# A change to a kernel

A Trainium2 kernel in raw Bass. Each change is traced through the code before it is run; then its result is given, and at the end why.

## The inputs

From the reference program:

~~~python
D_MODEL = 1024
BATCH = 1
SEQ = 1024
DEPTH = 1
DEC_BATCH = 8
DEC_SEQ = 8
PAST_LEN = 256
PAGE_SIZE = 128
HEAD_DIM = 64
N_HEADS = D_MODEL // HEAD_DIM
H_A = (3 * N_HEADS) // 8
G_B = N_HEADS // 4
H_C = N_HEADS - H_A - G_B
W_A = H_A * HEAD_DIM
W_B = G_B * HEAD_DIM
W_C = H_C * HEAD_DIM
MIX_WIDTH = W_A + W_B + W_C
GDN_CONV = 4
GDN_CHUNK = 64
CHUNK = 128
FOX_QBLOCK = 128
D_FF = 2816
FFN_CONV = 3
N_IN = 4 * W_A + 2 * H_A + 2 * W_B + 3 * W_C + H_C
EPS = 1e-6
NEG_INF = -1e30
kernel_name = 'hymba_gdn_gmlp_fox_convffn_step'
~~~

The reference program's inputs, by name, type and shape:

~~~text
x_prompt: float32 [1, 1024, 1024]
x_sample: float32 [8, 8, 1024]
state_gdn_conv: float32 [1, 8, 3, 1152]
state_gdn_S: float32 [1, 8, 6, 64, 64]
cache_fox_k: float32 [1, 20, 128, 6, 64]
cache_fox_v: float32 [1, 20, 128, 6, 64]
cache_fox_logf: float32 [1, 20, 128, 6]
state_ffn_conv: float32 [1, 8, 2, 5632]
page_table: int32 [8, 2]
c_prompt: float32 [1, 1024]
c_sample: float32 [8, 1024]
w_ada: float32 [1, 1024, 6144]
b_ada: float32 [1, 6144]
g_pre_mix: float32 [1, 1024]
g_post_mix: float32 [1, 1024]
g_pre_ffn: float32 [1, 1024]
g_post_ffn: float32 [1, 1024]
w_in: float32 [1, 1024, 3218]
w_out: float32 [1, 1024, 1024]
gdn_conv_w: float32 [1, 4, 1152]
gdn_A_log: float32 [1, 6]
gdn_dt_bias: float32 [1, 6]
gdn_norm_g: float32 [1, 64]
chunk_ln_g: float32 [1, 256]
chunk_ln_b: float32 [1, 256]
chunk_w_s: float32 [1, 4, 128, 128]
chunk_b_s: float32 [1, 4, 128]
fox_f_bias: float32 [1, 6]
w_up: float32 [1, 1024, 5632]
ffn_conv_w: float32 [1, 3, 5632]
w_down: float32 [1, 2816, 1024]
~~~

## The kernel

This version passes the check below. Parts that the changes do not touch are left out, as marked.

~~~python
import math
from contextlib import ExitStack
import concourse.bass as bass
import numpy as np
from concourse import mybir
F32 = mybir.dt.float32
BF16 = mybir.dt.bfloat16
F32R = mybir.dt.float32r
I32 = mybir.dt.int32
ACT = mybir.ActivationFunctionType
ALU = mybir.AluOpType
AX = mybir.AxisListType
P = 128
D = 1024
KD = D // P
# ... lines 16 to 30 left out
KF = D_FF // P
# ... lines 32 to 135 left out
    def __init__(self, eng, sem, base=0):
        self.eng, self.sem, self.base, self.n = eng, sem, base, 0
    def link(self, ins, K=None):
# ... lines 139 to 147 left out
    for sem, n in waits:
# ... lines 149 to 151 left out
        eng.wait_ge(sem, n)
def stage_semaphores(nc, own):
    taken = []
    def clear():
        nc.clear_and_free_semaphores(taken)
        nc.all_engine_barrier()
    own.callback(clear)
    def sem(name, ahead=0):
        taken.append(nc.alloc_semaphore(name=name))
        if ahead:
            nc.sync.sem_inc(taken[-1], ahead)
        return taken[-1]
    return sem
def flat(ap):
    return ap.rearrange("p a n -> p (a n)")
class Kernel:
    pass
def gain_shift(dve, K, n, psx, out, rows):
    if rows == P:
        for k in range(KD):
            last = dve.tensor_scalar(out[:, k, 0:P], psx[:, k, :], K.gain[:, n, k, 0:1], K.shift[:, n, k, 0:1],
                                     ALU.mult, ALU.add)
        return [last]
    steps = []
    for k in range(0, KD, 4):
        o = out[:, k:k + 4, 0:NSAMP].rearrange("p k (b s) -> p k b s", s=SSEQ)
        x = psx[:, k:k + 4, 0:NSAMP].rearrange("p k (b s) -> p k b s", s=SSEQ)
        for kk in range(4):
            g = K.gain[:, n, k + kk, 1:NSEQ].unsqueeze(2).broadcast_to([P, NBATCH, SSEQ])
            steps.append((o[:, kk], x[:, kk], g, ALU.mult))
    for k in range(KD):
        o = out[:, k, 0:NSAMP].rearrange("p (b s) -> p b s", s=SSEQ)
        s = K.shift[:, n, k, 1:NSEQ].unsqueeze(2).broadcast_to([P, NBATCH, SSEQ])
        steps.append((o, o, s, ALU.add))
    return steps
def token_projection(nc, ctx, K):
    with ExitStack() as own:
        sem = stage_semaphores(nc, own)
        sb = lambda n, s, d=F32: own.enter_context(nc.sbuf_tensor(n, s, d))
        NTT = NT + 1
        ROWS = [P] * NT + [NSAMP]
        STEPS = 3 * NTT
        FIRST = 4
        LATE = {2 + 3 * n: FIRST + n for n in range(NGRP - FIRST)}
        TURNED = (0, 1, 2, 3, 6, 7, 8, 9)
        LAST_TURNED = {g: sum(x < g for x in TURNED) for g in range(NGRP)}
        HALVES = 3
        wa = sb("wa", [P, HALVES, 4, 512])
        bT = sb("mod_bT", [P, 6 * KD])
        br = sb("mod_br", [NSEQ, 2, 512])
        cT = sb("cT", [P, KD, NSEQ])
        cs = sb("cs", [P, KD, 32])
        part = sb("mod_part", [P, 2, 512])
        mr = sb("mod_row", [NSEQ, 2, 512])
        modT = sb("modT", [P, 6 * KD, NSEQ])
        raw = K.w_raw
        wA = sb("tp_wA", [P, 2, KD, 512], F32R)
        wB = sb("tp_wB", [P, 2, KD, 384], F32R)
        xt = sb("tp_xt", [P, 2, D])
        junk = sb("tp_junk", [P, D], BF16)
        hs = sb("tp_hs", [P, KD, P])
        uv = sb("tp_uv", [P, 2, 2 * W_B])
        gb = sb("tp_gate", [P, 2, W_A])
        ob = sb("tp_ob", [P, 2, W_B])
        vs = sb("tp_vs", [P, 2, W_C])
        ss = sb("tp_ss", [P, 2, 4])
        mhalf = sb("tp_mhalf", [P, 1])
        st = sb("tp_st", [P, 6])
        mv = sb("tp_mv", [P, 4])
        gn = sb("tp_gn", [P, HD])
        lng = sb("tp_lng", [P, W_B])
        lnb = sb("tp_lnb", [P, W_B])
        wsT = sb("tp_wsT", [P, G_B, P])
        wsT8 = sb("tp_wsT8", [NSAMP, G_B, NSAMP])
        bs = sb("tp_bs", [P, 2, G_B])
        psX = own.enter_context(nc.psum_tensor("tp_psX", [P, KD, P], F32))
        psZ = [own.enter_context(nc.psum_tensor(f"tp_psZ{i}", [P, 512], F32)) for i in range(2)]
        psM = own.enter_context(nc.psum_tensor("tp_psM", [P, 512], F32))
        psP = own.enter_context(nc.psum_tensor("tp_psP", [P, 512], F32))
        psC = own.enter_context(nc.psum_tensor("tp_psC", [P, 512], F32))
# ... lines 232 to 239 stand in the diff
        ln_chain, ln_var, ln_v, ln_r, vln_set, mix_mm, ob_chain, ob_set, gate_set, half_set, ws_set, cv_out = (
            sem("tp_" + n) for n in "ln_chain ln_var ln_v ln_r vln_set mix_mm ob_chain ob_set gate_set half_set ws_set cv_out".split())
        block = own.enter_context(nc.Block())
        def cols(t):
            return slice(t * P, t * P + ROWS[t])
        def weights(s):
            return (wA, wB, wA)[s][:, :, :, 0:TM_PARTS[s][1]]
        @block.sync
        def _(sp):
            def x_load(t):
                after(sp, x_turned, t - 1)
                sp.dma_start(xt[0:ROWS[t], t % 2], K.x[cols(t)]).then_inc(x_in[t % 2], 16)
            def wa_load(g):
                if g not in TURNED:
                    after(sp, comb_out, g - 1)
                    sp.dma_start(br[:, g % 2], K.b_ada[g:g + 1].broadcast_to([NSEQ, 512])).then_inc(br_in[g % 2], 16)
                for half in range(2):
                    x = 2 * g + half
                    after(sp, mod_mm, x - HALVES + 1)
                    sp.dma_start(wa[:, x % HALVES], K.w_ada[g, :, 4 * half:4 * half + 4]).then_inc(wa_in[x % HALVES], 16)
            def raw_load(r):
                s, i = r // 4, r % 4
                c0, n = TM_PARTS[s]
                if r >= 2:
                    sp.wait_ge(wlo_d, min(4, r - 1))
                    after(sp, wlo_p, r - 5)
                sp.dma_start(raw[:, r % 2, :, 0:n], K.w_tm_d[:, 2 * i:2 * i + 2, c0:c0 + n]).then_inc(raw_in[r % 2], 16)
            def v_store(t):
                sp.wait_ge(z_out, 2 * NTT + t + 1)
                sp.dma_start(K.v_out[cols(t)], vs[0:ROWS[t], t % 2]).then_inc(v_out[t % 2], 16)
                sp.dma_start(K.scr_v[cols(t)], vs[0:ROWS[t], t % 2]).then_inc(v_out[t % 2], 16)
            sp.dma_start(cT[:], K.cT).then_inc(c_in, 16)
            wa_load(0)
# ... lines 273 to 279 stand in the diff
            raw_load(0)
            raw_load(1)
            x_load(2)
            for dst, src in ((gn[:], K.gn_d.broadcast_to([P, HD])), (lng[:], K.lng_d.broadcast_to([P, W_B])),
                             (lnb[:], K.lnb_d.broadcast_to([P, W_B])), (wsT[:], K.wsT_d), (wsT8[:], K.wsT8_d),
                             (bs[:], K.bs_d)):
# ... lines 286 to 297 stand in the diff
                if s == 1 and t in (0, 1, 2, 3):
                    raw_load(8 + t)
                if k in LATE:
                    g = LATE[k]
                    if g + 1 < NGRP:
                        wa_load(g + 1)
                if k - 2 in LATE and LATE[k - 2] not in TURNED:
                    g = LATE[k - 2]
                    sp.wait_ge(comb_out, g + 1)
                    sp.dma_start(K.scr[:, g * 512:(g + 1) * 512], mr[:, g % 2]).then_inc(scr_out[g % 2], 16)
                u = k - 3
                if 0 <= u < NTT:
                    sp.wait_ge(ob_set, u + 1)
                    sp.dma_start(K.scr_tok[cols(u), W_A:W_A + W_B], ob[0:ROWS[u], u % 2]).then_inc(ob_out[u % 2], 16)
                if k == STEPS - 4:
                    sp.wait_ge(wlo_d, 4)
                    sp.wait_ge(wlo_p, 7)
                    sp.dma_start(flat(raw[:, 0]), K.w_fm_d[0].rearrange("p k n -> p (k n)")).then_inc(K.w_fm_in, 16)
                if u == NT:
                    sp.dma_start(K.chunk_v, uv[0:NSAMP, NT % 2, W_B:2 * W_B]).then_inc(cv_out, 16)
                u = k - 1 - NTT
                if 0 <= u < NTT:
                    sp.wait_ge(gate_set, u + 1)
                    sp.dma_start(K.scr_tok[cols(u), 0:W_A], gb[0:ROWS[u], u % 2]).then_inc(gate_out[u % 2], 16)
                if k - 1 >= 2 * NTT:
                    v_store(k - 1 - 2 * NTT)
            v_store(NT)
            sp.wait_ge(cv_out, 16)
            for k in range(2):
                n = (NT + 2 - k) // 2
                sp.wait_ge(ob_out[k], 16 * n)
                sp.wait_ge(gate_out[k], 16 * n)
                sp.wait_ge(v_out[k], 32 * n)
                sp.wait_ge(scr_out[k], 32)
        @block.gpsimd
        def _(pool):
            pool.memset(mhalf[:], -0.5).then_inc(half_set, 1)
            pool.memset(cs[:], 0.0).then_inc(cs_clear, 1)
            pool.wait_ge(half_set, 1)
            def norm(t):
                n = ROWS[t]
                pool.wait_ge(sumsq, t + 1)
                pool.tensor_scalar(ss[0:n, t % 2, 1:2], ss[0:n, t % 2, 0:1], 1.0 / D, EPS, ALU.mult, ALU.add).then_inc(ms_set, 1)
                pool.wait_ge(ms_set, t + 1)
                pool.tensor_tensor(ss[0:n, t % 2, 2:3], ss[0:n, t % 2, 1:2], mhalf[0:n], ALU.pow).then_inc(r_set, 1)
            def tril():
                pool.wait_ge(small_in, 96)
                pool.wait_ge(K.cst_in, 32)
                pool.tensor_tensor(wsT[:], wsT[:], K.tri.unsqueeze(1).broadcast_to([P, G_B, P]), ALU.mult).then_inc(ws_set, 1)
                pool.tensor_tensor(wsT8[:], wsT8[:], K.tri8.unsqueeze(1).broadcast_to([NSAMP, G_B, NSAMP]), ALU.mult)\
                    .then_inc(ws_set, 1)
            def lo(t):
                pool.wait_ge(hi_set, t + 1)
                pool.tensor_tensor(K.h_lo[:, :, cols(t)], hs[:, :, 0:ROWS[t]], K.h_hi[:, :, cols(t)], ALU.subtract).then_inc(lo_set, 1)
            def spread(t):
                n = ROWS[t]
                pool.wait_ge(ln_var, t + 1)
                pool.tensor_scalar(mv[0:n, 2:3], mv[0:n, 1:2], EPS, None, ALU.add).then_inc(ln_v, 1)
                pool.wait_ge(ln_v, t + 1)
                pool.tensor_tensor(mv[0:n, 3:4], mv[0:n, 2:3], mhalf[0:n], ALU.pow).then_inc(ln_r, 1)
            def split(r):
                s, i = r // 4, r % 4
                n = TM_PARTS[s][1]
                pool.wait_ge(whi_set, r + 1)
                pool.tensor_tensor(weights(s)[:, 1, 2 * i:2 * i + 2], raw[:, r % 2, :, 0:n], weights(s)[:, 0, 2 * i:2 * i + 2],
                                   ALU.subtract).then_inc(wlo_p, 1)
            norm(0)
            norm(1)
# ... lines 366 to 380 stand in the diff
        def _(pe):
            def turn(t):
                n = ROWS[t]
                pe.wait_ge(xn_set, t + 1)
                after(pe, h_set, t)
                for kk in range(KD):
                    last = pe.transpose(psX[:, kk, 0:n], xt[0:n, t % 2, kk * P:(kk + 1) * P], K.ident[0:n, 0:n])
                last.then_inc(x_turned, 1)
            def project(g):
                for half in range(2):
                    x = 2 * g + half
                    pe.wait_ge(wa_in[x % HALVES], 16 * (x // HALVES + 1))
                    if half == 0:
                        after(pe, part_set, g)
                    for q in range(4):
                        last = pe.matmul(psP[32 * q:32 * q + 32, :], cs[:, 4 * half + q, :], wa[:, x % HALVES, q, :], start=(half == 0),
                                         stop=(half == 1))
                    last.then_inc(mod_mm, 1)
            def combine(g):
                pe.wait_ge(part_set, g + 1)
                after(pe, comb_out, g)
                pick = K.cst[:, C_SEL9:C_SEL9 + NSEQ]
                if g in TURNED:
                    for c in range(4):
                        last = pe.matmul(psC[:, c * NSEQ:(c + 1) * NSEQ], part[:, g % 2, c * P:(c + 1) * P], pick, start=True, stop=True)
                else:
                    last = pe.matmul(psC[0:NSEQ, :], pick, part[:, g % 2, :], start=True, stop=True)
                last.then_inc(comb_mm, 1)
            def gemm(k):
                s, t = k // NTT, k % NTT
                n, w = TM_PARTS[s][1], weights(s)
                if s == 0:
# ... lines 413 to 418 stand in the diff
                        else:
                            pe.wait_ge(wlo_p, 4 * (s - 1) + kk // 2 + 1)
                    for m, (h, x) in enumerate(((K.h_hi, 0), (K.h_hi, 1), (K.h_lo, 0))):
                        last = pe.matmul(psZ[k % 2][0:ROWS[t], 0:n], h[:, kk, cols(t)], w[:, x, kk, :],
                                         start=(kk == 0 and m == 0), stop=(kk == KD - 1 and m == 2))
                last.then_inc(z_mm, 1)
            def mix(t):
                n = ROWS[t]
                if t == 0:
                    pe.wait_ge(ws_set, 2)
                pe.wait_ge(vln_set, t + 1)
                after(pe, ob_set, t)
                for g in range(G_B):
                    w = wsT[:, g, :] if n == P else wsT8[:, g, :]
                    last = pe.matmul(psM[0:n, g * HD:(g + 1) * HD], w, uv[0:n, t % 2, W_B + g * HD:W_B + (g + 1) * HD],
                                     start=True, stop=True)
                last.then_inc(mix_mm, 1)
            pe.wait_ge(c_silu, 1)
            project(0)
            pe.wait_ge(K.cst_in, 32)
            turn(0)
            for g in range(1, FIRST):
                project(g)
                combine(g - 1)
            combine(FIRST - 1)
            turn(1)
            for k in range(STEPS):
# ... lines 446 to 453 stand in the diff
                    project(LATE[k])
                if k - 1 in LATE:
# ... lines 456 to 462 stand in the diff
                n = ROWS[t]
                act.wait_ge(x_in[t % 2], 16 * (t // 2 + 1))
                act.activation(junk[0:n], xt[0:n, t % 2], ACT.Square, accum_out=ss[0:n, t % 2, 0:1]).then_inc(sumsq, 1)
                act.wait_ge(r_set, t + 1)
                act.activation(xt[0:n, t % 2], xt[0:n, t % 2], ACT.Copy, scale=ss[0:n, t % 2, 2:3]).then_inc(xn_set, 1)
            def collect(g):
                act.wait_ge(mod_mm, 2 * g + 2)
                after(act, comb_mm, g - 1)
                act.activation(part[:, g % 2], psP[:], ACT.Copy).then_inc(part_set, 1)
            def split(r):
                s, i = r // 4, r % 4
                n = TM_PARTS[s][1]
                act.wait_ge(raw_in[r % 2], 16 * (r // 2 + 1))
                if s == 2:
                    act.wait_ge(z_mm, NTT)
                act.activation(weights(s)[:, 0, 2 * i:2 * i + 2], raw[:, r % 2, :, 0:n], ACT.Copy).then_inc(whi_set, 1)
            def hi(t):
                act.wait_ge(h_set, t + 1)
                act.activation(K.h_hi[:, :, cols(t)], hs[:, :, 0:ROWS[t]], ACT.Copy).then_inc(hi_set, 1)
            def result(k):
                s, t = k // NTT, k % NTT
                n, z = ROWS[t], psZ[k % 2][0:ROWS[t], 0:TM_PARTS[s][1]]
                act.wait_ge(z_mm, k + 1)
                if s == 0:
                    after(act, ob_set, t - 1)
                    act.activation(uv[0:n, t % 2], z, ACT.Gelu_apprx_tanh).then_inc(z_out, 1)
                elif s == 1:
                    after(act, gate_out[t % 2], 16 * (t // 2))
                    act.activation(gb[0:n, t % 2], z, ACT.Silu).then_inc(z_out, 1)
                else:
                    after(act, v_out[t % 2], 32 * (t // 2))
                    act.activation(vs[0:n, t % 2], z, ACT.Copy).then_inc(z_out, 1)
            norm(0)
            norm(1)
            for g in range(FIRST):
                collect(g)
            split(0)
            split(1)
            hi(0)
            norm(2)
# ... lines 503 to 516 stand in the diff
        @block.vector
        def _(dve):
            ln = Chain(dve, ln_chain)
            oc = Chain(dve, ob_chain)
            def take(g):
                dve.wait_ge(comb_mm, g + 1)
                if g in TURNED:
                    dve.tensor_tensor(modT[:, 4 * g:4 * g + 4, :], psC[:, 0:4 * NSEQ].rearrange("p (c n) -> p c n", c=4),
                                      bT[:, 4 * g:4 * g + 4].unsqueeze(2).broadcast_to([P, 4, NSEQ]), ALU.add).then_inc(comb_out, 1)
                else:
                    if g >= 10:
                        dve.wait_ge(scr_out[g % 2], 16)
                    dve.wait_ge(br_in[g % 2], 16 * (1 if g < 10 else 2))
                    dve.tensor_tensor(mr[:, g % 2], psC[0:NSEQ, :], br[:, g % 2], ALU.add).then_inc(comb_out, 1)
            def split(r):
                s, i = r // 4, r % 4
                n = TM_PARTS[s][1]
                dve.wait_ge(whi_set, r + 1)
                dve.tensor_tensor(weights(s)[:, 1, 2 * i:2 * i + 2], raw[:, r % 2, :, 0:n], weights(s)[:, 0, 2 * i:2 * i + 2],
                                  ALU.subtract).then_inc(wlo_d, 1)
            def gains(n):
                shift, scale = ((0, 1), (3, 4))[n]
                dve.wait_ge(comb_out, (4, 10)[n])
                dve.wait_ge(K.cst_in, 32)
                dve.scalar_tensor_tensor(K.gain[:, n], modT[:, scale * KD:(scale + 1) * KD, :], 1.0,
                                         K.gpre[:, n, :].unsqueeze(2).broadcast_to([P, KD, NSEQ]), ALU.add, ALU.mult).then_inc(g_done, 1)
                dve.tensor_copy(K.shift[:, n], modT[:, shift * KD:(shift + 1) * KD, :]).then_inc(g_done, 1)
                dve.wait_ge(g_done, 2 * n + 2)
            def h(t):
                dve.wait_ge(x_turned, t + 1)
                after(dve, lo_set, t)
                made = gain_shift(dve, K, 0, psX, hs, ROWS[t])
                if t < NT:
                    made[0].then_inc(h_set, 1)
                else:
                    chain = Chain(dve, h_chain)
                    for n, (o, a, b, op) in enumerate(made):
                        ins = dve.tensor_tensor(o, a, b, op)
                        if n == len(made) // 2 - 1:
                            chain.link(ins)
                    ins.then_inc(h_set, 1)
            def moments(t):
                n = ROWS[t]
                dve.wait_ge(z_out, t + 1)
                ln.link(dve.bn_stats(st[0:n], uv[0:n, t % 2, W_B:2 * W_B]))
                dve.bn_aggr(mv[0:n, 0:2], st[0:n]).then_inc(ln_var, 1)
            def layernorm(t):
                n = ROWS[t]
                v = uv[0:n, t % 2, W_B:2 * W_B]
                dve.wait_ge(ln_r, t + 1)
                if t == 0:
                    dve.wait_ge(small_in, 96)
                ln.link(dve.tensor_scalar(v, v, mv[0:n, 0:1], mv[0:n, 3:4], ALU.subtract, ALU.mult))
                ln.link(dve.tensor_tensor(v, v, lng[0:n], ALU.mult))
                dve.tensor_tensor(v, v, lnb[0:n], ALU.add).then_inc(vln_set, 1)
            def gated(t):
                n = ROWS[t]
                o = ob[0:n, t % 2]
                b = bs[0:n, 0 if n == P else 1, :].unsqueeze(2).broadcast_to([n, G_B, HD])
                after(dve, ob_out[t % 2], 16 * (t // 2))
                dve.wait_ge(mix_mm, t + 1)
                oc.link(dve.tensor_tensor(o.rearrange("p (g d) -> p g d", g=G_B),
                                          psM[0:n, 0:W_B].rearrange("p (g d) -> p g d", g=G_B), b, ALU.add))
                dve.tensor_tensor(o, o, uv[0:n, t % 2, 0:W_B], ALU.mult).then_inc(ob_set, 1)
            def gate(t):
                n = ROWS[t]
# ... lines 583 to 591 stand in the diff
            split(1)
            h(1)
            split(2)
            split(3)
            for k in range(STEPS):
                if 1 <= k <= NTT:
                    moments(k - 1)
                if k + 2 < NTT:
                    h(k + 2)
                if 1 <= k <= NTT:
                    layernorm(k - 1)
                if 2 <= k <= NTT + 1:
                    gated(k - 2)
                if k - 1 in LATE:
                    take(LATE[k - 1])
                    if LATE[k - 1] == 9:
                        gains(1)
                if k - 1 >= NTT and k - 1 < 2 * NTT:
                    gate(k - 1 - NTT)
def feature_projection(nc, ctx, K):
    with ExitStack() as own:
        sem = stage_semaphores(nc, own)
        sb = lambda n, s, d=F32: own.enter_context(nc.sbuf_tensor(n, s, d))
        RING = 2
        wf = sb("fp_w", [P, RING, KD, P])
        w_hi = sb("fp_whi", [P, RING, KD, P], F32R)
        w_lo = sb("fp_wlo", [P, RING, KD, P], F32R)
        zp = sb("fp_zp", [P, 2, TAPS_A - 1 + SEQ])
        zs = sb("fp_zs", [P, 2, NBATCH, TAPS_A - 1 + SSEQ])
        yb = sb("fp_y", [P, 3, TOK])
        sq = sb("fp_sq", [P, PAIRS, TOK])
        rb = sb("fp_r", [32 * PAIRS, TOK])
        prev = sb("fp_prev", [P, FT_A, NBATCH, TAPS_A - 1])
        cw = sb("fp_cw", [P, FT_A, TAPS_A])
        pst = sb("fp_pst", [P, FT_A, TAPS_A - 1])
        sst = sb("fp_sst", [P, FT_A, NBATCH, TAPS_A - 1])
        bias = sb("fp_bias", [P, 2])
        nexpA = sb("fp_nexpA", [P, 1])
        reset = sb("fp_reset", [P, TOK])
        ln = reset[0:2 * H_A]
        rowx = sb("fp_rowx", [P, TOK])
        rowe = sb("fp_rowe", [P, TOK])
        logf = sb("fp_logf", [P, TOK])
        ps = [own.enter_context(nc.psum_tensor(f"fp_ps{i}", [P, 3, 512], F32)) for i in range(2)]
        psR = own.enter_context(nc.psum_tensor("fp_psR", [P, 512], F32))
        psN = own.enter_context(nc.psum_tensor("fp_psN", [P, 512], F32))
        w_in = [sem(f"fp_w_in{k}") for k in range(RING)]
        small_in, fm_mm, fm_out, halo_set = sem("fp_small_in"), sem("fm_mm"), sem("fm_out"), sem("halo_set")
        conv_chain, conv_set, silu_set, st_copied, st_out = (sem("conv_chain"), sem("conv_set"), sem("silu_set"),
                                                             sem("st_copied"), sem("st_out"))
        zero_set, row_act, row_dve, row_mm, row_tm, fin = (sem("zero_set"), sem("row_act"), sem("row_dve"), sem("row_mm"),
                                                           sem("row_tm"), sem("fp_fin"))
        sq_set, n_mm, r_set = sem("fp_sq_set"), sem("fp_n_mm"), sem("fp_r_set")
        r_out, w_hi_set, w_lo_set, v_in = sem("fp_r_out"), sem("fp_w_hi_set"), sem("fp_w_lo_set"), sem("fp_v_in")
        ln_set, row_in = sem("fp_ln_set"), sem("fp_row_in")
        q_out = [sem(f"fp_q_out{k}") for k in range(3)]
        k_out = sem("k_out")
        NQK = 2 * PAIRS
        PIECES = ((0, 512), (512, 512), (SEQ, NSAMP))
        N_BANK = (psN, psR, psN)
        block = own.enter_context(nc.Block())
        @block.sync
        def _(sp):
            sp.dma_start(wf[:, 1], K.w_fm_d[1]).then_inc(w_in[1], 16)
            for dst, src in ((prev[:], K.gprev_d), (cw[:], K.gconv_d), (bias[:], K.bias_d), (reset[32:32 + H_A], K.reset_d[0:H_A]),
                             (reset[64:64 + H_A], K.reset_d[H_A:])):
                sp.dma_start(dst, src).then_inc(small_in, 16)
            sp.dma_start(K.vx[:, 0:NT], K.scr_v[0:SEQ].rearrange("(t p) n -> p t n", p=P)).then_inc(v_in, 16)
            sp.dma_start(K.vx[0:NSAMP, NT], K.scr_v[SEQ:TOK]).then_inc(v_in, 16)
            for i in range(FT):
                if i + RING < FT:
                    if i:
                        sp.wait_ge(w_lo_set, i + 1)
                    sp.dma_start(wf[:, i % RING], K.w_fm_d[i + RING]).then_inc(w_in[i % RING], 16)
                if i == 1:
                    sp.wait_ge(row_dve, 10)
                    sp.dma_start(K.rows[R_LNB:R_LNB + H_A], logf[0:H_A]).then_inc(row_in, 16)
                    sp.dma_start(K.logf_out, logf[64:64 + H_C]).then_inc(k_out, 16)
                    sp.dma_start(K.scr_nd, K.rows[64:64 + H_C, 0:SEQ]).then_inc(k_out, 16)
                a = i - 3
# ... lines 672 to 695 left out
        def _(pe):
            def norm(g, p):
                c, w = PIECES[p]
                if p < 2:
                    pe.wait_ge(sq_set, PAIRS * (g + 1))
                    after(pe, r_set, 3 * g)
                else:
                    pe.wait_ge(r_set, 3 * g + 1)
                for j in range(PAIRS):
                    last = pe.matmul(N_BANK[p][32 * j:32 * j + 32, 0:w], K.cst[:, C_HALF:C_HALF + 32], sq[:, j, c:c + w],
                                     start=True, stop=True)
                last.then_inc(n_mm, 1)
            def turn(t):
                n = P if t < NT else NSAMP
                after(pe, row_tm, t - 1)
                pe.matmul((psR, psN)[t % 2][0:n, 0:5 * H_A], K.rows[:, t * P:t * P + n], K.cst[:, C_COMB:C_COMB + 5 * H_A],
                          start=True, stop=True).then_inc(row_mm, 1)
            for i in range(FT):
# ... lines 714 to 718 left out
                for kk in range(KD):
# ... lines 720 to 723 left out
                    if g is not None and kk == KD - 1:
                        norm(g, 0)
                        norm(g, 1)
                    if 0 <= t <= NT and kk == 1:
# ... lines 728 to 731 left out
                        turn(t)
                    if 0 <= t < NT and kk == 5:
                        turn(t + 1)
                pe.wait_ge(w_lo_set, i + 1)
                for kk in range(KD):
                    if g is not None and kk == KD // 2:
                        norm(g, 2)
# ... lines 739 to 741 left out
            turn(NT)
# ... lines 743 to 750 left out
        def _(pool):
# ... lines 752 to 756 left out
            pool.wait_ge(small_in, 80)
            def split(i):
                pool.wait_ge(w_hi_set, i + 1)
                after(pool, fm_mm, i - 1)
                pool.tensor_tensor(w_lo[:, i % 2], K.w_fm_raw if i == 0 else wf[:, i % 2], w_hi[:, i % 2], ALU.subtract)\
                    .then_inc(w_lo_set, 1)
# ... lines 763 to 775 left out
        def _(act):
            act.wait_ge(zero_set, 3)
            def split(i):
                if i == 0:
                    act.wait_ge(K.w_fm_in, 16)
                else:
                    act.wait_ge(w_in[i % 2], 16 * (i // 2 + i % 2))
                after(act, fm_mm, i - 1)
                act.activation(w_hi[:, i % 2], K.w_fm_raw if i == 0 else wf[:, i % 2], ACT.Copy).then_inc(w_hi_set, 1)
# ... lines 785 to 805 left out
            act.wait_ge(small_in, 80)
# ... lines 807 to 846 left out
        def _(dve):
            dve.wait_ge(small_in, 80)
# ... lines 849 to 870 left out
            def norm(g):
                after(dve, r_out, 16 * PAIRS * g)
                for p, (c, w) in enumerate(PIECES):
                    dve.wait_ge(n_mm, 3 * g + p + 1)
                    dve.tensor_scalar(rb[:, c:c + w], N_BANK[p][0:32 * PAIRS, 0:w], EPS, 1.0 if g else float(HD), ALU.add, ALU.mult)\
                        .then_inc(r_set, 1)
# ... lines 877 to 897 left out
            for i in range(FT_A):
                conv(i)
                if 0 < i <= NQK and i % PAIRS == 0:
                    norm(i // PAIRS - 1)
# ... lines 902 to 905 left out
def forgetting_attention(nc, ctx, K):
    with ExitStack() as own:
        sem = stage_semaphores(nc, own)
# ... lines 909 to 1024 left out
        def _(pe):
# ... lines 1026 to 1037 left out
            def turn(u):
                for hh in range(2):
                    pe.wait_ge(dg_set, 2 * u + hh + 1)
                    for b in range(0, tile_of(u) + 1, 4):
                        n = group_of[u, hh, b]
                        if n >= 2:
                            transposed(pe, n - 2)
                        for x in range(groups[n][3]):
                            last = pe.matmul(psT[n % 2][:, x, :], pb[:, u % 2, hh, (b + x) * P:(b + x + 1) * P], dg[:, u % 2, hh, :],
                                             start=True, stop=True)
                        last.then_inc(t_mm, 1)
# ... lines 1049 to 1095 left out
            for u in range(UNITS + 2):
                if u < UNITS:
                    scores(u)
                if 1 <= u <= UNITS:
                    turn(u - 1)
# ... lines 1101 to 1210 left out
def delta_rule(nc, ctx, K):
    with ExitStack() as own:
        sem = stage_semaphores(nc, own)
# ... lines 1214 to 1387 left out
        def _(pool):
# ... lines 1389 to 1423 left out
            def norm(i):
                n = SIZE[i]
                pool.wait_ge(red_set, i + 1)
                pool.tensor_scalar(ss[0:n, 1], ss[0:n, 0], 1.0 / HD, EPS, ALU.mult, ALU.add).then_inc(rn_chain, 1)
                pool.wait_ge(rn_chain, i + 1)
                pool.tensor_tensor(ss[0:n, 2], ss[0:n, 1], mhalf[0:n], ALU.pow).then_inc(rn_set, 1)
# ... lines 1430 to 1448 left out
            for i in range(NP):
# ... lines 1450 to 1458 left out
                norm(i)
# ... lines 1460 to 1798 left out
            def split(p):
                c, w = PIECES[p]
                after(dve, p_lo, p)
                dve.wait_ge(p_hi, p + 1)
                dve.tensor_tensor(less[:, 0:w], mixed_in[p][0:2 * H, 0:w], parts[0:2 * H, c:c + w], ALU.subtract).then_inc(p_less, 1)
                dve.wait_ge(p_less, p + 1)
                after(dve, p_out, p)
                dve.tensor_copy(mid[:, 0:w], less[:, 0:w]).then_inc(p_mid, 1)
                dve.wait_ge(p_mid, p + 1)
                dve.tensor_tensor(parts[64:SPLIT, c:c + w], less[:, 0:w], mid[:, 0:w], ALU.subtract).then_inc(p_lo, 1)
# ... lines 1809 to 1906 left out
def output_projection(nc, ctx, K):
    with ExitStack() as own:
        sem = stage_semaphores(nc, own)
        sb = lambda n, s, d=F32: own.enter_context(nc.sbuf_tensor(n, s, d))
        NTT = NT + 1
# ... lines 1912 to 1939 left out
        def _(sp):
# ... lines 1941 to 1953 left out
            for t in range(2, NTT):
# ... lines 1955 to 1986 left out
        def _(pe):
# ... lines 1988 to 1998 left out
            def turn(t):
                n = ROWS[t]
                pe.wait_ge(xn_set, t + 1)
                after(pe, h2_set, t)
                for kk in range(KD):
                    last = pe.transpose(psX[:, kk, 0:n], xn[0:n, t % 2, kk * P:(kk + 1) * P], K.ident[0:n, 0:n])
                last.then_inc(turned, 1)
# ... lines 2006 to 2010 left out
            for t in range(FRONT, NTT):
                gemm(t)
                for _ in range(2 if t == FRONT + 1 else 1):
                    turn(turned_to)
# ... lines 2015 to 2028 left out
            turn(NT - 1)
            front(1).then_inc(K.front_mm, 1)
            turn(NT)
# ... lines 2032 to 2074 left out
        def _(dve):
# ... lines 2076 to 2106 left out
            for t in range(1, NTT):
# ... lines 2108 to 2125 left out
def ffn_up(nc, ctx, K):
    with ExitStack() as own:
        sem = stage_semaphores(nc, own)
# ... lines 2129 to 2151 left out
        (small_in, hi_set, lo_set, s_set, td, th_set, mm0, mm, tap_set, e0_set, p1_set, c11_set, u2_set, u3_set, u4_set, c22_set,
         c12_set, c21_set, chain_s, conv_a_set, conv_b_set, gelu_set, y_set, zero_set, halo_a, halo_b, copied_a, copied_b) = (sem("fu_" + n) for n in (
             "small_in hi_set lo_set s_set td th_set mm0 mm tap_set e0_set p1_set c11_set u2_set u3_set u4_set c22_set "
# ... lines 2155 to 2198 left out
        def _(sp):
# ... lines 2200 to 2224 left out
            sp.dma_start(prev[:], K.fprev_d).then_inc(small_in, 16)
            sp.dma_start(cw[:], K.fconv_d).then_inc(small_in, 16)
# ... lines 2227 to 2303 left out
        def _(pool):
# ... lines 2305 to 2349 left out
            pool.wait_ge(small_in, 32)
# ... lines 2351 to 2393 left out
        def _(act):
# ... lines 2395 to 2438 left out
            def first_tap(j, k):
                if j < PLAIN:
                    act.wait_ge(e0_set, half_at(j, k, 1) + 1)
                    if j == 0:
                        act.wait_ge(small_in, 32)
# ... lines 2444 to 2616 left out
def ffn_down(nc, ctx, K):
    with ExitStack() as own:
        sem = stage_semaphores(nc, own)
# ... lines 2620 to 2745 left out
        def _(sp):
# ... lines 2747 to 2760 left out
            def x_load(q):
                if q <= SAMPLE:
                    after(sp, out_set, q - 1)
                sp.dma_start(residual(q), K.scr_x[token_of(q):token_of(q) + rows_of(q)]).then_inc(x_in[q], 16)
# ... lines 2765 to 2771 left out
            for g in range(RING, LAST):
# ... lines 2773 to 2786 left out
                if g in (HF * P7, HF * P7 + 1):
                    x_load(g - HF * P7)
                q = (g - HF * P7 - 9) // 2 + 2
                if (g - HF * P7 - 9) % 2 == 0 and 2 <= q <= SAMPLE:
                    x_load(q)
                if g == HF * P4 + RING:
                    for q in range(SAMPLE + 1, TILES):
                        x_load(q)
# ... lines 2795 to 3083 left out
def build(nc, A, O):
    K = Kernel()
    with ExitStack() as ctx:
        sb = lambda stack, n, s, d=F32, side="left": stack.enter_context(nc.sbuf_tensor(n, s, d, side=side))
        sem = lambda n: ctx.enter_context(nc.semaphore(n))
        K.x, K.cT, K.w_ada, K.b_ada, K.b_adaT, K.cst_d, K.gpre_d = A["x"], A["cT"], A["w_ada"], A["b_ada"], A["b_adaT"], A["cst"], A["gpre"]
        K.dcst_d = A["dcst"]
        K.w_tm_d, K.gn_d, K.lng_d, K.lnb_d, K.wsT_d, K.wsT8_d, K.bs_d = (A[n] for n in "w_tm gn lng lnb wsT wsT8 bs".split())
        K.w_fm_d, K.gprev_d, K.gconv_d, K.bias_d, K.reset_d = (A[n] for n in "w_fm gprev gconv bias reset".split())
        K.page_table, K.ckT, K.cv, K.clf, K.s0_d = (A[n] for n in "page_table ckT cv clf s0".split())
        K.w_out_d, K.gpost_d, K.w_up_d, K.fprev_d, K.fconv_d, K.w_down_d = (
            A[n] for n in "w_out gpost w_up fprev fconv w_down".split())
        K.y, K.v_out, K.chunk_v, K.p_gconv, K.s_gconv, K.k_out, K.logf_out, K.p_S, K.s_S, K.p_fconv, K.s_fconv = (
            O[n] for n in "y v chunk_v p_gconv s_gconv k logf p_S s_S p_fconv s_fconv".split())
        K.scr = nc.dram_tensor("scr_mod", (NSEQ, 6 * D), F32).ap()
        K.scr_x = nc.dram_tensor("scr_x1", (TOK, D), F32).ap()
        K.scr_tok = nc.dram_tensor("scr_tok", (TOK, W_A + W_B), F32).ap()
        K.scr_qkv = nc.dram_tensor("scr_qkv", (NT + 1, P, FT_A, P), F32).ap()
        scr_la = nc.dram_tensor("scr_la", (NT + 1, H_A * (P * P + P)), F32).ap()
        scr_lq = nc.dram_tensor("scr_lq", (NT + 1, P, H_A * P), F32).ap()
        K.la_at = lambda i, n, a: (head_squares(scr_la[i], n) if a else
                                   scr_lq[i, 0:n, 0:H_A * n].rearrange("s (h t) -> s h t", t=n))
        K.la_blocks = lambda i, n: diagonal_blocks(scr_la[i], n)
        K.scr_T = nc.dram_tensor("scr_T", (2, NT + 1, 8 * H_A, 256), F32).ap()
        K.scr_v = nc.dram_tensor("scr_v", (TOK, W_C), F32).ap()
        K.scr_nd = nc.dram_tensor("scr_nd", (H_C, SEQ), F32).ap()
        K.scr_y = nc.dram_tensor("scr_y", (KF, P, TOK), F32).ap()
        K.cst_in = sem("cst_in")
        K.y_kept = [sem(f"y_kept{k}") for k in range(2)]
# ... lines 3113 to 3162 left out
def kernel(**inputs):
# ... lines 3164 to 3180 left out
    turn = lambda v: v.reshape(*v.shape[:-1], 2, KF, P).swapaxes(-3, -2).reshape(v.shape)
    conv = lambda w: np.ascontiguousarray(w.reshape(w.shape[0], -1, P).transpose(2, 1, 0))
    before = lambda s: np.ascontiguousarray(s.reshape(*s.shape[:2], -1, P).transpose(3, 2, 0, 1))
    arrays = {
# ... lines 3185 to 3187 left out
        "b_ada": a["b_ada"].reshape(NGRP, 512), "b_adaT": part(a["b_ada"][0]),
# ... lines 3189 to 3204 left out
        "w_up": tile(up), "fprev": before(turn(a["state_ffn_conv"][0])), "fconv": conv(turn(a["ffn_conv_w"][0])),
# ... lines 3206 to 3235 left out
~~~

## The check

Each version is built for the chip and then run in the instruction-level simulator with its race detector on. The run must end, and the outputs must be finite and agree with the reference within bounds. A version can fail by a data race, a semaphore race, a deadlock, NaN or inf, wrong values, a read of memory that it has not written, or a refusal by the build. The simulator fills memory that was never written with NaN and refuses most reads of bytes that still belong to an earlier tile. The race detector takes semaphore waits and drains, with what follows from them, as order. Queue order serves between TensorE's matmuls and transposes, except in the row-tile case below; on another engine it does not order a compute instruction's write after an earlier compute instruction's read, whatever the distance. It also counts as data races, when nothing orders them, two engines on one PSUM bank and 32-partition quadrant, reads included; two matmuls from different row tiles of one tiling mode into one bank and quadrant; and two Pool instructions in which different Q7 cores both read or both write the same 16 partitions, the cores being counted from each operand's start partition. A wait on an engine's compute instruction covers its earlier compute instructions. Most reads of SBUF or PSUM bytes last written under another tensor's name are refused, padding included.

## Change 1, to the kernel above

~~~diff
--- before.py
+++ after.py
@@ -232,8 +232,8 @@
         wa_in = [sem(f"tp_wa_in{k}") for k in range(HALVES)]
         br_in, scr_out, raw_in, x_in, gate_out, ob_out, v_out = (
             [sem(f"tp_{n}{k}") for k in range(2)] for n in "br_in scr_out raw_in x_in gate_out ob_out v_out".split())
-        c_in, small_in, cs_clear, c_silu, mod_mm, part_set, comb_mm, comb_out, g_done = (
-            sem("tp_" + n) for n in "c_in small_in cs_clear c_silu mod_mm part_set comb_mm comb_out g_done".split())
+        c_in, bT_in, small_in, cs_clear, c_silu, mod_mm, part_set, comb_mm, comb_out, g_done = (
+            sem("tp_" + n) for n in "c_in bT_in small_in cs_clear c_silu mod_mm part_set comb_mm comb_out g_done".split())
         whi_set, wlo_d, wlo_p, sumsq, ms_set, r_set, xn_set, x_turned, h_set, h_chain, hi_set, lo_set, z_mm, z_out = (
             sem("tp_" + n) for n in ("whi_set wlo_d wlo_p sumsq ms_set r_set xn_set x_turned h_set h_chain hi_set lo_set "
                                      "z_mm z_out").split())
@@ -273,7 +273,7 @@
             x_load(0)
             sp.dma_start(K.cst[:], K.cst_d).then_inc(K.cst_in, 16)
             sp.dma_start(K.gpre[:], K.gpre_d).then_inc(K.cst_in, 16)
-            sp.dma_start(bT[:], K.b_adaT).then_inc(c_in, 16)
+            sp.dma_start(bT[:], K.b_adaT).then_inc(bT_in, 16)
             x_load(1)
             for g in range(1, FIRST):
                 wa_load(g)
@@ -286,12 +286,13 @@
                 sp.dma_start(dst, src).then_inc(small_in, 16)
             wa_load(FIRST)
             raw_load(2)
+            x_load(3)
             raw_load(3)
             raw_load(4)
             raw_load(5)
             for k in range(STEPS):
                 s, t = k // NTT, k % NTT
-                if s == 0 and t + 3 < NTT:
+                if s == 0 and 0 < t and t + 3 < NTT:
                     x_load(t + 3)
                 if s == 0 and t in (2, 3):
                     raw_load(4 + t)
@@ -366,15 +367,16 @@
             lo(0)
             norm(2)
             lo(1)
+            norm(3)
             tril()
             for k in range(STEPS):
                 s, t = k // NTT, k % NTT
+                if 0 < k < NTT - 3:
+                    norm(k + 3)
                 if 1 <= k <= NTT:
                     spread(k - 1)
                 if k + 2 < NTT:
                     lo(k + 2)
-                if k + 3 < NTT:
-                    norm(k + 3)
                 if s < 2 and 1 <= t <= 4:
                     split(4 * s + 3 + t)
         @block.tensor
@@ -413,6 +415,8 @@
                     pe.wait_ge(lo_set, t + 1)
                 after(pe, z_out, k - 1)
                 for kk in range(KD):
+                    if k == 0 and kk == KD - 2:
+                        turn(2)
                     if t == 0 and kk % 2 == 0:
                         if s == 0:
                             pe.wait_ge(wlo_d, kk // 2 + 1)
@@ -446,8 +450,6 @@
                 if 0 < k < NTT - 2:
                     turn(k + 2)
                 gemm(k)
-                if k == 0:
-                    turn(2)
                 if 1 <= k <= NTT:
                     mix(k - 1)
                 if k in LATE:
@@ -456,7 +458,7 @@
                     combine(LATE[k - 1])
         @block.scalar
         def _(act):
-            act.wait_ge(c_in, 32)
+            act.wait_ge(c_in, 16)
             act.wait_ge(cs_clear, 1)
             act.activation(cs[:, :, 0:NSEQ], cT[:], ACT.Silu).then_inc(c_silu, 1)
             def norm(t):
@@ -503,14 +505,15 @@
             split(2)
             hi(1)
             split(3)
+            norm(3)
             for k in range(STEPS):
                 s, t = k // NTT, k % NTT
                 if k - 1 in LATE:
                     collect(LATE[k - 1])
+                if 0 < k < NTT - 3:
+                    norm(k + 3)
                 if k + 2 < NTT:
                     hi(k + 2)
-                if k + 3 < NTT:
-                    norm(k + 3)
                 if s < 2 and 1 <= t <= 4:
                     split(4 * s + 3 + t)
                 result(k)
@@ -583,9 +586,9 @@
                 g = gb[0:n, t % 2].rearrange("p (h d) -> p h d", d=HD)
                 dve.wait_ge(z_out, NTT + t + 1)
                 dve.tensor_tensor(g, g, gn[0:n].unsqueeze(1).broadcast_to([n, H_A, HD]), ALU.mult).then_inc(gate_set, 1)
+            dve.wait_ge(bT_in, 16)
             for g in range(FIRST):
                 take(g)
-            dve.wait_ge(c_in, 32)
             gains(0)
             h(0)
             split(0)
~~~

### Trace

**1. Hunks in order.**
- Semaphores: `bT_in` is added beside `c_in`.
- sync: the `bT` load now increments `bT_in`. `x_load(3)` moves between `raw_load(2)` and `raw_load(3)`, and the loop loads `t + 3` only for `0 < t`.
- gpsimd: `norm(3)` moves before `tril()`, and `norm(k + 3)` moves to the head of each step for `0 < k < NTT - 3`.
- tensor: `turn(2)` moves from after `gemm(0)` into `gemm(0)` at kk = 6. It touches `psX`, `xt[:, 0]` and `x_turned`.
- scalar: the `c_in` wait drops from 32 to 16, `norm(3)` moves before the loop, and later norms move before `hi(k + 2)`.
- vector: `wait_ge(bT_in, 16)` stands before the four `take` calls, and the `c_in` 32 wait goes.

**2. Tile coverage.** NT = 8, NTT = 9, STEPS = 27. On sync, tiles 0, 1, 2, 3 are explicit and t = 1..5 gives 4..8. On Pool and ScalarE, norms 0..3 are explicit and `0 < k < 6` gives 4..8. On PE, turns 0 and 1 come early, 2 is in `gemm(0)`, and `0 < k < 7` gives 3..8. Each tile occurs once, in ascending order, so all values such as `t + 1` and `16 * (t // 2 + 1)` still match.

**3. Is `bT` read before it lands?** The only printed reader is `take(g)` in its TURNED branch. DVE waits for `bT_in` >= 16 before g = 0. One DMA feeds that semaphore, and by the Trainium skill's DMA page the full 16 means all the data has landed. Later takes follow on the same engine. Closed.

**4. Can `c_in` 16 be met by another increment?** Only `dma_start(cT[:], K.cT).then_inc(c_in, 16)` remains. ScalarE waits for the full count, then for `cs_clear`, then reads `cT`. DVE's dropped wait protected `bT`; `gains(0)` has its own waits on `comb_out` 4 and `cst_in` 32. Both DMA semaphores are waited in full before the stage clears them. One extra name in a stage of about 53 is small against the 256 on the core, of which some are reserved.

**5. Does `x_load(3)` overwrite live `xt[:, 1]`?** It waits `x_turned` >= 2, so `turn(1)` is complete. `turn(1)` waited for `xn_set` >= 2, which covers the in-place Copy and the earlier Square of norm(1). `x_in[1]` was already at 16 through that same chain, so two DMAs never share it in flight. The same holds for `x_load(4)`, with `x_turned` 3 and slot 0.

**6. Can sync stick at `x_load(3)` ahead of `raw_load(3)`?** `turn(1)` precedes the gemm loop on PE. It needs `xn_set` 2, from the early norm(1), and `h_set` 1. `h(0)` follows the four takes and `gains(0)`, and needs no raw weights. Before it on sync, `wa_load(4)` needs `comb_out` 3 and `mod_mm` 6 and 7, given by projects 0..3 and combines 0..2. `raw_load(2)` needs `wlo_d` 1, from split(0) after `h(0)`. Nothing here needs `raw_load(3)`.

**7. The inserted `turn(2)`.** It waits `xn_set` 3 and `h_set` 2. ScalarE reaches norm(2) after split(0), split(1), hi(0); Pool reaches it after lo(0). `x_load(2)` only needed `turn(0)`. `h(1)` on DVE needs `x_turned` 2 and `lo_set` 1. None waits for `z_mm`. PE at kk = 0, 2, 4 needs `wlo_d` 1, 2, 3; the third needs ScalarE split(2), after norm(2), and DVE split(2), after h(1). Neither needs `turn(2)`. At kk = 6 the turn runs, then `wlo_d` 4 comes from split(3), whose ScalarE half follows `hi(1)`. No cycle.

**8. Does the insertion harm the open sum in `psZ[0]`?** `psX` is 8 x 128 fp32 = 4096 bytes, two banks; `psZ0` is a separate 2048-byte bank. The Trainium skill's PSUM page limits the clearing of written bits to the bank written, so `psZ0` keeps its bits. The transposes' bank was last read by `h(1)`, whose last instruction carries `h_set` 2. `last` is local to `turn`, so `z_mm` still rides on the gemm's final matmul. All row tiles are full.

**9. norm(3) before the loops.** ScalarE does split(3), then norm(3): `x_in[1]` >= 32 comes from `x_load(3)`, already issued. Pool norm(3) follows lo(1), which needs `hi_set` 2, earlier on ScalarE. They then exchange `sumsq` 4 and `r_set` 4. `tril()` now comes later; `mix(0)` needs `ws_set` 2 only after `gemm(1)`, and Pool's norm(3) depends on neither.

**10. Races on `ss`.** ScalarE writes `ss[:, 1, 0:1]` for t = 3 after waiting `r_set` 2, hence after Pool's read. Pool writes columns 1 and 2 after `sumsq` 4, which comes after the ScalarE Copy that read column 2 as scale. `junk` rewrites are separated by the `r_set` waits, which follow the previous Square through `sumsq`.

**11. Step k = 0 and k = 1.** At k = 0 ScalarE does hi(2): `h_set` 3 needs `x_turned` 3 (step 7) and `lo_set` 2. Then result(0). At k = 1 ScalarE starts with norm(4): `x_load(4)` needs `x_turned` 3, already given. Pool norm(4) follows lo(2), which needs `hi_set` 3. PE `turn(3)` needs `xn_set` 4 and `h_set` 3, both given before. `h(3)` needs `x_turned` 4 and `lo_set` 3. Pool then does spread(0), after norm(4): `ln_var` 1 comes from moments(0), before h(3). layernorm(0) then gets `ln_r` 1, and `mix(0)` goes.

**12. k = 2 and k = 3, where sync can block.** At k = 2 sync issues `x_load(5)` on `x_turned` 4, then `raw_load(6)` on `wlo_p` 1, then `wa_load(5)`, whose second half needs `mod_mm` 9 from project(4), after gemm(2) and mix(1). ScalarE norm(5) needs only `x_load(5)`, already issued; mix(1) gets layernorm(1) after spread(1). Project(4) does not need `x_load(6)`. At k = 3 `x_load(6)` needs `x_turned` 5 from `turn(4)`; norm(6) now precedes hi(5), but `turn(5)` needs `xn_set` 6 and `h_set` 5, both made at k = 2.

**13. k = 4, k = 5.** `x_load(7)` precedes the `comb_out` 5 wait on sync, and take(4) at DVE's k = 3 needs no later load. `x_load(8)` needs `x_turned` 7 from `turn(6)`, which uses norm(6). ScalarE norm(8) then waits `x_in[0]` 80: the five even tiles 0, 2, 4, 6, 8. `turn(8)` at k = 6 takes n = 64. No cycle.

**14. `hs` and `h_lo`.** `h(t)` still waits `lo_set` t, and lo follows hi through `hi_set`. Moving norms ahead of hi removes no wait. Pool operands start at partition 0, so cores keep their own partitions.

**15. Weighing.** No fault was found. The riskiest access is the transpose of tile 2 into `psX` inside the open accumulation. `after(pe, h_set, t)` closes it, with separate banks. The `bT` read is closed by `dve.wait_ge(bT_in, 16)`. The forecast is a pass.

Verdict before the run: it passes the check (chance of passing: 95 in 100).

### Result

The version passed the check. It also gave the right result on a Trainium2 chip.

## Why change 1 passed

A near version deadlocked:

~~~text
DeadlockException: Deadlock detected!
simulate(): machine quiescent with 39 timeline(s) still parked — deadlock:
  core 0 I-1417: parked on SemWait { wait: SyncWait { sync_type: semaphore, id: 139, ant_name: Some("tp_h_set"), wait_mode: sem_ge_imm, wait_value: Some(1), wait_reg: None }, receive_overhead_ns: 8 }
  core 0 I-1598: parked on SemWait { wait: SyncWait { sync_type: semaphore, id: 121, ant_name: Some("tp_c_in"), wait_mode: sem_ge_imm, wait_value: Some(32), wait_reg: None }, receive_overhead_ns: 11 }
[cut]
~~~

From that version to this one:

~~~diff
--- before.py
+++ after.py
@@ -590,5 +590,4 @@
             for g in range(FIRST):
                 take(g)
-            dve.wait_ge(c_in, 32)
             gains(0)
             h(0)
~~~

The change splits one counter in two. `sp.dma_start(bT[:], K.b_adaT)` now raises `bT_in`, so `c_in` gets a single increment of 16, from the `cT` load. Every wait for 32 on it therefore has to go. ScalarE's wait drops to `act.wait_ge(c_in, 16)`. DVE's wait for 32 is removed, and `dve.wait_ge(bT_in, 16)` stands before the first `take`, which reads `bT`.

The near version kept `dve.wait_ge(c_in, 32)` after the takes. The message shows it: an instruction parked on `tp_c_in` with value 32, which 16 can never meet. `gains(0)` and `h(0)` stand behind it on DVE, so `h_set` never reaches 1. The other printed line is parked on `tp_h_set` for 1. It is likely ScalarE's `hi(0)` or PE's `turn(1)`, since both wait for that value and the message names no engine. The rule comes from the code's count and the message: a `>=` wait above the sum of all increments never passes.

The moved turn holds too. `turn(2)` inside `gemm(0)` needs `xn_set` 3 and `h_set` 2, and neither depends on `z_mm`. `psX` and `psZ` are separate tensors, so clearing the written bits of the transpose's bank leaves the open sum alone.

The trace in hindsight. The forecast was right. Step 4 decided it: one increment remains on `c_in`, ScalarE asks for 16, and DVE's wait for 32 is gone; step 3 closes `bT` through `bT_in`. The near version's deadlock confirms that the removal in step 4 was necessary. Steps 6, 7, 9 and 11 to 13 trace the moved loads, norms and turn; the pass settles their doubts about a cycle for the simulator, and the separate chip result was right as well. Recounted: NTT 9, STEPS 27, 53 semaphores, `psX` 4096 bytes, `x_in[1]` 32 for tile 3, `x_in[0]` 80 for tile 8, `mod_mm` 9 for `wa_load(5)`. One sentence of step 4 is false: DVE's dropped wait had not protected `bT` in the first four `take` calls, since it stood after them. ScalarE's old wait for 32 did, through `c_silu`, the projects and combines on PE, and `comb_mm`; lowering it to 16 is why `bT_in` must be waited for before the takes.

To carry over. When a DMA's increment moves from a shared semaphore to its own, total what the old semaphore still receives and compare it with every remaining wait on it, on every engine. Then check that the new wait precedes the first read of the moved buffer.
